# A change to a kernel

A Trainium2 kernel in raw Bass. Each change is traced through the code before it is run; then its result is given, and at the end why.

## The inputs

From the reference program:

~~~python
D_MODEL = 1024
BATCH = 1
SEQ = 512
DEPTH = 2
CTX_LEN = 256
GRID_W = 64
EPS = 1e-6
A_WIDTH = D_MODEL // 4
A_HEADS = 4
A_HEAD_DIM = A_WIDTH // A_HEADS
CHUNK = 128
B_WIDTH = D_MODEL // 2
B_HEADS = 4
B_V_DIM = B_WIDTH // B_HEADS
B_QK_DIM = B_V_DIM // 2
ROPE_AXIS_DIM = B_QK_DIM // 2
ROPE_THETA = 10000.0
Q_BLOCK = 128
C_WIDTH = D_MODEL // 4
C_CONV = 31
MIX_WIDTH = A_WIDTH + B_WIDTH + C_WIDTH
QK_COLS = B_HEADS * 2 * B_QK_DIM
COL_A = 0
COL_Q = COL_A + 2 * A_WIDTH
COL_K = COL_Q + QK_COLS
COL_V = COL_K + QK_COLS
COL_C = COL_V + B_WIDTH
IN_COLS = COL_C + 2 * C_WIDTH
D_FF = ((8 * D_MODEL // 3 + 127) // 128) * 128
FFN_CONV = 3
F32 = jnp.float32
HEAD_DIM = 64
A_HEADS_2 = 8
A_KV_HEADS = 2
A_GROUP = A_HEADS_2 // A_KV_HEADS
B_HEADS_2 = 8
NA_ROWS = 8
NA_COLS = 16
MLA_HEADS = 16
MLA_Q_LORA = 768
MLA_KV_LORA = 256
MLA_NOPE_DIM = 64
MLA_ROPE_DIM = 32
MLA_V_DIM = 64
D_FF_2 = 2816
CONV_WIDTH = 3
N_MOD = 6
DEEPNORM_ALPHA = (2 * DEPTH) ** 0.25
def setup_inputs(seed=0):
    out = dict(first_inputs(seed))
    for name, value in second_inputs(seed + 1).items():
        if name != "x":
            out[name + "_2"] = value
    return out
def setup_inputs(seed=0):
    import zlib
    import numpy as np
    out = dict(_drawn_inputs(seed))
    spreads = {}
    factors = {'ln_v_g': 3.447,
     'ln_v_b': 7.989,
     'b_s': 7.976,
     'q_norm_g': 6.572,
     'k_norm_g': 6.123,
     'subln_g': 2.703,
     'conv_b': 8.0,
     'ln_c_g': 4.355,
     'ln_c_b': 8.0,
     'ffn_conv_b': 5.193,
     'ctx_2': 8.0,
     'c_ctx_2': 4.069,
     'l0_q_gain_2': 8.0,
     'l0_k_gain_2': 8.0,
     'l0_rpb_2': 6.536,
     'l0_ln1_b_2': 2.817,
     'l0_conv_b_2': 8.0,
     'l0_ln2_b_2': 2.819,
     'l1_cq_gain_2': 8.0,
     'l1_ckv_gain_2': 8.0,
     'l1_w_uq_2': 5.805,
     'l1_ln1_b_2': 2.945,
     'l1_conv_b_2': 36.073,
     'l1_ln2_b_2': 2.876}
    for name, (base, spread) in spreads.items():
        noise = np.random.default_rng([zlib.crc32(name.encode()), seed]).standard_normal(out[name].shape)
        drawn = base * np.exp(spread * noise) if base else spread * noise
        out[name] = __import__('jax').numpy.asarray(drawn.astype(out[name].dtype))
    for name, factor in factors.items():
        out[name] = (out[name] * factor).astype(out[name].dtype)
    return out
~~~

## The kernel

This version passes the check below. Parts that the changes do not touch are left out, as marked.

~~~python
import math
from contextlib import ExitStack, contextmanager
import numpy as np
import concourse.bass as bass
from concourse import mybir
ALU = mybir.AluOpType
ACT = mybir.ActivationFunctionType
AX = mybir.AxisListType
F32 = mybir.dt.float32
F32R = mybir.dt.float32r
P = 128
D = 1024
DC = D // P
LAT, CTX = 512, 256
TOK = LAT + CTX
NTC = TOK // P
# ... lines 17 to 29 left out
def shape_constants():
    c = np.zeros((P, CONST_COLS), np.float32)
    rot = np.zeros((2, P, P), np.float32)
# ... lines 33 to 37 left out
        rot[0, k, i] = s
    for i in range(P):
        k, s = (i + 1, -1.0) if i % 2 == 0 else (i - 1, 1.0)
        rot[1, k, i] = s
# ... lines 42 to 64 left out
        self.t0 = None
def spans(toks):
    return [(0, LAT), (LAT, CTX)] if toks == TOK else [(0, toks)]
def build(nc, d, out):
    lin = []
    def add(*a, **k):
        x = Linear(*a, **k)
        x.t0 = sum(y.n for y in lin)
# ... lines 73 to 75 left out
    for blk in range(2):
        for l in range(2):
            L = {"blk": blk, "l": l, "T": LAT if l else TOK}
            T = L["T"]
            if blk == 0:
                src = {n: d[n][l] for n in ("w_mod", "w_in", "w_out", "w_gate", "w_val", "w_down")}
# ... lines 82 to 116 left out
    with ctx:
        base = nc.sbuf_base
        arena = ctx.enter_context(nc.sbuf_tensor("arena", [P, (nc.sbuf_usable_end - base - 64) // 4], F32))
        at = [(base + 31) // 32 * 32]
# ... lines 121 to 128 left out
        X = place("X", [P, DC, TOK])
# ... lines 130 to 133 left out
        big = lambda c: BIG[:, c * TOK:(c + 1) * TOK]
# ... lines 135 to 147 left out
        TMP = [place(f"TMP{i}", [P, TOK]) for i in range(3)]
        CST = place("CST", [P, CONST_COLS])
# ... lines 150 to 158 left out
        ROT32 = CST[64:96, 256:288]
        PSTG = place("PSTG", [P, P], F32, pt0 + 10240)
        ROT = place("ROT", [P, P], F32, pt0 + 10752)
        COS = place("COS", [P, LAT], F32, pt0)
        SIN = place("SIN", [P, LAT], F32, pt0 + LAT * 4)
# ... lines 164 to 170 left out
        assert 8 * CONVW <= 6272 and 6272 + 512 * 7 <= 4 * TOK * 4
        MW = [place(f"MW{i}", [P, DC, 1024], F32, big0 + i * 32768) for i in range(2)]
        BIAS = [place(f"BIAS{i}", [P, 14 * 64], F32, e0 + i * 3584) for i in range(2)]
        VTG = place("VTG", [P, NTC, P], F32, e0 + 2 * 3584)
        KSW = TMP[2]
# ... lines 176 to 178 left out
        KR = place("KR", [P, TOK], F32, r0 + 6 * LAT * 4 + 2 * TOK * 4)
        h0 = r0
        QHD = [place(f"QHD{i}", [P, LAT], F32, h0 + i * LAT * 4) for i in range(2)]
        KHD = [place(f"KHD{i}", [P, TOK], F32, h0 + 4096 + i * TOK * 4) for i in range(2)]
# ... lines 183 to 188 stand in the diff
        STAT, AUX = PS[2], PS[3]
        biasd = nc.dram_tensor("bias_rows", (64, 120 * 64), F32, kind="Internal").ap()
        def sem(name):
            return ctx.enter_context(nc.semaphore(name))
        class S:
# ... lines 194 to 196 left out
            tile_free = sem("tile_free")
# ... lines 198 to 208 left out
            dve_step = sem("dve_step")
# ... lines 210 to 231 left out
            turn_free = sem("turn_free")
            rope_in = sem("rope_in")
            rot_done = sem("rot_done")
            rot_free = sem("rot_free")
# ... lines 236 to 246 left out
            exp_done = sem("exp_done")
            p_ready = sem("p_ready")
            t_done = sem("t_done")
            pt_ready = sem("pt_ready")
            o_done = sem("o_done")
            o_hi = sem("o_hi")
            o_free = sem("o_free")
# ... lines 254 to 268 left out
            hd_ready = sem("hd_ready")
# ... lines 270 to 281 left out
        def positive(value):
            return not isinstance(value, int) or value > 0
        class Walk:
# ... lines 285 to 294 left out
            def seen(self, sem, n=1, lag=0):
                self.taken[sem] = self.taken.get(sem, 0) + n
                return self.value(self.taken, sem) - lag if self.taken[sem] > lag else 0
            def one(self, sem, at=None):
                if at is None:
                    self.made[sem] = self.made.get(sem, 0) + 1
                    at = self.value(self.made, sem)
                self.last = (sem, at)
                return 1
# ... lines 304 to 321 left out
        for li, L in enumerate(layers):
            l, rows = L["l"], []
            if L["blk"] == 0:
                v = lambda n: d[n][l]
                rows = [("b", v("b_mod"), 48), ("g1", v("norm1_g"), 8), ("g2", v("norm2_g"), 8), ("vg", v("ln_v_g"), 2),
# ... lines 327 to 331 left out
            else:
                v = lambda n: d[f"l{l}_{n}_2"]
                rows = [("b", v("b_ada"), 48), ("n1g", v("ln1_g"), 8), ("n1b", v("ln1_b"), 8), ("n2g", v("ln2_g"), 8),
# ... lines 335 to 380 left out
        def _(sp):
            w = Walk(sp)
            def load(x, j, t, s):
# ... lines 384 to 386 left out
                if x.name == "up":
                    gate, val, f0 = x.w
                    src, c0 = (gate, val)[s % 2]
                    f = (j - s) // 2 if isinstance(j, int) else None
                    c = c0 + (f0 + f) * P if f is not None else None
                else:
                    src = x.w
                    c = x.cols[j] if isinstance(j, int) else j * P
                k0 = x.k0 * P
                rows = src[k0:k0 + x.kc * P, :].rearrange("(k p) m -> p k m", p=P)
# ... lines 397 to 399 left out
            def load_up_loop(x):
                gate, val, f0 = x.w
                with w.loop((x.n - 2) // 2, {}) as i:
                    for s in range(2):
                        slot = (x.t0 + s) % 2
                        sp.wait_ge(S.lo_ready, i * 2 + (x.t0 + s - 1))
                        src, c0 = (gate, val)[s]
                        rows = src.rearrange("(k p) m -> p k m", p=P)
# ... lines 408 to 499 left out
        def attention_groups(L):
# ... lines 501 to 509 left out
            elif l == 0:
                for h in range(8):
                    rows = slice(64 * (h % 2), 64 * (h % 2) + 64)
# ... lines 513 to 516 left out
                for h in range(8):
                    rows = slice(64 * (h % 2), 64 * (h % 2) + 64)
# ... lines 519 to 534 left out
        def _(pe):
            w = Walk(pe)
            turns = [0]
            units = [0, 0]
            def mm(o, a, b, start, stop):
                return pe.matmul(o, a, b, start=start, stop=stop)
# ... lines 541 to 553 left out
            def linear(x, hi, lo):
                def body(j, t, s):
                    jj = j if isinstance(j, int) else 0
                    tile(t, x.t0 + s, x.kc, m_of[x.t0 + jj], x.toks[jj], hi, lo)
                tiles(w, x, body, {})
            def turn_tokens(n, first):
                pe.wait_ge(S.x_landed, 16 * first)
                for j in range(n):
                    if before := w.seen(S.in_copied, 1, 2):
                        pe.wait_ge(S.in_copied, before)
# ... lines 564 to 567 left out
                pe.wait_ge(S.in_copied, w.taken[S.in_copied])
                pe.transpose(AUX[:, 0:P], BIG[:, 0:P], IDENT).then_inc(S.in_turned, w.one(S.in_turned))
            def norm(groups, toks, center, chunk, full=True):
                for grp in groups:
# ... lines 572 to 577 left out
                    for k, c in enumerate(grp):
                        if k == 0:
                            if before := w.seen(S.std_ready, 1, 1):
                                pe.wait_ge(S.std_ready, before)
# ... lines 582 to 587 left out
                pe.wait_ge(S.std_ready, w.taken[S.std_ready])
            def turn_chunks(batches):
                for b in batches:
                    if before := w.seen(S.turn_free, 1, 2):
                        pe.wait_ge(S.turn_free, before)
                    ps = (STAT, AUX)[turns[0] % 2]
                    turns[0] += 1
                    for k, (src, n, rows) in enumerate(b):
                        last = pe.transpose(ps[:, k * n:(k + 1) * n], src, IDENT[rows, rows])
                    last.then_inc(S.turned, w.one(S.turned))
            def turns_read():
                if positive(w.taken.get(S.turn_free, 0)):
                    pe.wait_ge(S.turn_free, w.taken.get(S.turn_free, 0))
            def rope(chunks):
                pe.wait_ge(S.rope_landed, 48 * (li + 1))
                for c in chunks:
                    pe.wait_ge(S.rope_in, w.seen(S.rope_in))
# ... lines 605 to 611 stand in the diff
                            pe.wait_ge(S.exp_done, before)
                        ps = PS[(w.taken[S.exp_done] - 1) % 2]
                        q = qt[rows, G["q0"] + u * P:G["q0"] + (u + 1) * P]
                        k0, nk = G["j0"] * P, G["nj"] * P
                        for a in range(0, nk, 512):
                            n = min(512, nk - a)
                            last = mm(ps[:, a:a + n], q, kt[rows, k0 + a:k0 + a + n], True, True)
                        last.then_inc(S.s_done, w.one(S.s_done))
                def turn_p(G, u):
                    pe.wait_ge(S.p_ready, w.seen(S.p_ready))
                    if before := w.seen(S.pt_ready, 1, 1):
                        pe.wait_ge(S.pt_ready, before)
                    src = TMP[G["pslot"][u]]
                    for j in range(G["nj"]):
                        last = pe.transpose(STAT[:, j * P:(j + 1) * P], src[:, j * P:(j + 1) * P], IDENT)
                    last.then_inc(S.t_done, w.one(S.t_done))
                def values(G):
                    pe.wait_ge(S.pt_ready, w.taken[S.pt_ready])
                    if before := w.seen(S.o_free, 1, 2):
                        pe.wait_ge(S.o_free, before)
                    o = o_psum(units[1], G)
                    units[1] += 1
                    for j in range(G["nj"]):
                        last = mm(o, G["v"](G["j0"] + j), PT[:, j, 0:G["nq"]], j == 0, j == G["nj"] - 1)
# ... lines 636 to 646 stand in the diff
                        turn_p(*todo[n - 1])
                pe.wait_ge(S.o_free, w.taken[S.o_free])
                pe.wait_ge(S.pt_ready, w.taken[S.pt_ready])
            pe.wait_ge(S.const_landed, 16)
            pe.wait_ge(S.ones_ready, 1)
            params_seen = 0
            batches_in = 0
            for li, L in enumerate(layers):
# ... lines 655 to 661 left out
                for part, (rows, todo) in enumerate(PARAMS[li][1]):
                    params_seen += sum(2 if cnt < 0 else 1 for _, _, cnt in todo)
                    pe.wait_ge(S.param_landed, 16 * params_seen)
                    if before := w.seen(S.par_copied, 1, 1):
                        pe.wait_ge(S.par_copied, before)
                    pe.transpose(AUX[:, 512:512 + rows], PSTG[0:rows, :], IDENT[0:rows, 0:rows]).then_inc(S.par_turned, w.one(S.par_turned))
                if blk == 0:
                    pe.wait_ge(S.lam_in, w.seen(S.lam_in))
                    mm(AUX[:, 0:2], ONES[0:64, :], LAM[0:64, 0:2], True, True).then_inc(S.lam_done, w.one(S.lam_done))
# ... lines 671 to 684 left out
                if blk == 0:
                    pe.wait_ge(S.tile_free, L["w_in"].t0 + 20)
# ... lines 687 to 690 left out
                    for h in range(4):
                        pe.wait_ge(S.ws_landed, 16 * (4 * l + h + 1))
                        if before := w.seen(S.ws_copied, 1, 1):
                            pe.wait_ge(S.ws_copied, before)
                        if h == 0:
                            turns_read()
                        pe.transpose(AUX[:, 0:P], WSN[:], IDENT).then_inc(S.ws_turned, w.one(S.ws_turned))
                    pe.wait_ge(S.ws_copied, w.taken[S.ws_copied])
                    for c in range(2):
                        if before := w.seen(S.gate_free, 1, 1):
                            pe.wait_ge(S.gate_free, before)
# ... lines 702 to 706 left out
                    pe.wait_ge(S.gate_free, w.taken[S.gate_free])
# ... lines 708 to 716 left out
                elif l == 0:
                    pe.wait_ge(S.tile_free, L["w_in"].t0 + 18)
                    turn_chunks([[(big(c)[:, j * P:(j + 1) * P], P, slice(0, P)) for j in range(NTC)] for c in (5, 14, 15, 16, 17)])
                    turns_read()
                    norm([(c,) for c in (4, 0, 1, 2, 3)], TOK, False, big, full=False)
                    rope((4, 0, 1, 2, 3))
# ... lines 723 to 725 left out
                    softmax_units(todo)
                else:
                    linear(L["w_in"], HH, HL)
                    pe.wait_ge(S.tile_free, L["w_in"].t0 + 9)
                    norm([(0, 1)], TOK, False, lambda c: RCK[:, c, :])
                    norm([range(6)], LAT, False, lambda c: RCQ[:, c, :])
                    pe.wait_ge(S.rope_in, w.seen(S.rope_in))
                    if before := w.seen(S.rot_free, 1, 1):
# ... lines 734 to 769 stand in the diff
                pe.wait_ge(S.tile_free, L["w_out"].t0 + 8)
                norm([range(DC)], T, blk == 1, lambda c: X[:, c, :])
                for half in range(2):
                    if half == 0:
                        pe.wait_ge(S.h_ready, w.seen(S.h_ready, DC))
                    up, dn = L["ffn"][half]
                    linear(up, HH, HL)
                    pe.wait_ge(S.ffn_lo, w.seen(S.ffn_lo, HFF))
                    linear(dn, MH, ML)
                pe.wait_ge(S.tile_free, L["ffn"][1][1].t0 + 8)
# ... lines 780 to 782 left out
            for j in range(LAT // P):
                if before := w.seen(S.out_copied, 1, 2):
                    pe.wait_ge(S.out_copied, before)
# ... lines 786 to 790 left out
        def _(act):
            w = Walk(act)
            turns = [0]
            units = [0, 0]
            EPSB = LAM[:, 7:8]
            def run(o, i, f, name=None, at=None, **k):
                act.wait_ge(*w.last)
                act.activation(o, i, f, **k).then_inc(name, w.one(name, at))
            def split(t, s, kc, m):
# ... lines 800 to 803 left out
                act.activation(SPH[slot][:, 0:kc, 0:m], RAW[slot][:, 0:kc, 0:m], ACT.Copy).then_inc(S.hi_ready, 1)
            def split_next(t, s, x, looped):
                if looped:
                    slot = (s + 1) % 2
                    i, off = looped
                    n = (off + 1) // 2
                    act.wait_ge(S.slab_landed[slot], i * 16 + 16 * (n + 1))
                    act.wait_ge(S.tile_done, t)
                    act.activation(SPH[slot][:, 0:x.kc, :], RAW[slot][:, 0:x.kc, :], ACT.Copy).then_inc(S.hi_ready, 1)
                elif t + 1 < n_tiles:
                    split(t + 1, s + 1, kc_of[t + 1], m_of[t + 1])
            def linear(x, evac, per=None, tail=None):
                def body(j, t, s):
                    looped = None if isinstance(t, int) else (w.i, x.t0 + s)
                    split_next(t, x.t0 + s, x, looped)
                    evac(j, t, x.t0 + s)
                tiles(w, x, body, per or {}, tail or (lambda t: (S.hi_ready, t + 1)))
            def norm(groups, toks, chunk, dim, center=False):
                for grp in groups:
                    for c in grp:
                        if center:
                            act.wait_ge(S.centered, w.seen(S.centered))
                        if before := w.seen(S.sq_used, 1, 2):
                            act.wait_ge(S.sq_used, before)
# ... lines 828 to 831 left out
                    act.wait_ge(S.sq_used, w.taken[S.sq_used])
                    if before := w.seen(S.rs_free, 1, 1):
                        act.wait_ge(S.rs_free, before)
# ... lines 835 to 837 left out
            def make_h():
                for c in range(DC):
                    act.wait_ge(S.h_mid, w.seen(S.h_mid))
                    act.wait_ge(*w.last)
                    act.activation(HH[:, c, 0:w.toks], TMP[c % 2][:, 0:w.toks], ACT.Copy)\
                        .then_inc(S.h_hi, w.one(S.h_hi))
            def mix(c, src, toks):
                act.wait_ge(S.mix_in, w.seen(S.mix_in))
                act.wait_ge(*w.last)
                act.activation(HH[:, c, 0:toks], src[:, 0:toks], ACT.Copy).then_inc(S.mix_hi, w.one(S.mix_hi))
            def read_turns(dsts, n):
                for dst, cnt in dsts:
                    act.wait_ge(S.turned, w.seen(S.turned))
                    ps = (STAT, AUX)[turns[0] % 2]
                    turns[0] += 1
# ... lines 853 to 859 stand in the diff
                        si = w.taken[S.max_ready] - 1
                        s = si % 2
                        if G["kind"] != "near":
                            if positive(len(G["maps"]) == 2 and units[0] or units[0] - 1):
                                act.wait_ge(S.t_done, len(G["maps"]) == 2 and units[0] or units[0] - 1)
                        nk = G["nj"] * P
                        if G["kind"] == "near":
                            act.wait_ge(*w.last)
                            act.activation(TMP[s][:, 0:nk], TMP[s][:, 0:nk], ACT.Exp, bias=SM[:, 2 + s:3 + s], accum_out=SM[:, 4 + s:5 + s])\
                                .then_inc(S.exp_done, w.one(S.exp_done))
                        else:
                            act.wait_ge(*w.last)
                            act.activation(TMP[s][:, 0:nk], PS[s][:, 0:nk], ACT.Exp, bias=SM[:, 2 + s:3 + s], scale=L["scale"], accum_out=SM[:, 4 + s:5 + s])\
                                .then_inc(S.exp_done, w.one(S.exp_done))
                    units[0] += 1
                def read_pt(G, u):
                    act.wait_ge(S.t_done, w.seen(S.t_done))
                    if u == 0:
                        if positive(units[1]):
                            act.wait_ge(S.o_done, units[1])
                    nk = G["nj"]
                    act.wait_ge(*w.last)
                    act.activation(PT[:, 0:nk, u * P:(u + 1) * P], STAT[:, 0:nk * P].rearrange("p (j n) -> p j n", n=P), ACT.Copy)\
                        .then_inc(S.pt_ready, w.one(S.pt_ready))
# ... lines 884 to 895 stand in the diff
                        act.wait_ge(*w.last)
                        act.activation(HH[G["rows"], G["dst"], G["q0"]:G["q0"] + G["nq"]], o_psum(outs[0], G), ACT.Copy)\
                            .then_inc(S.o_hi, w.one(S.o_hi))
                        outs[0] += 1
                    elif 2 <= n and todo[n - 2][1] == todo[n - 2][0]["nq"] // P - 1:
# ... lines 901 to 906 left out
            for li, L in enumerate(layers):
# ... lines 908 to 923 left out
                if blk == 0:
                    act.wait_ge(S.lam_done, w.seen(S.lam_done))
                    act.wait_ge(*w.last)
                    act.activation(LAM[:, 2:4], AUX[:, 0:2], ACT.Exp).then_inc(S.lam_exp, w.one(S.lam_exp))
# ... lines 928 to 932 left out
                if blk == 0:
                    def evac(j, t, s):
# ... lines 935 to 937 left out
                        act.activation(big(c)[:, 0:toks], LIN[s % 2][:, 0:toks], ACT.Gelu_apprx_tanh if c < 4 else ACT.Copy)\
                            .then_inc(S.tile_free, w.one(S.tile_free, t + 1))
# ... lines 940 to 970 left out
                elif l == 0:
                    act.wait_ge(S.bias_filled, 16)
                    def evac(j, t, s):
# ... lines 974 to 976 left out
                        act.activation(big(c), LIN[s % 2][:, 0:TOK], ACT.Copy)\
                            .then_inc(S.tile_free, w.one(S.tile_free, t + 1))
# ... lines 979 to 985 left out
                else:
                    def evac(j, t, s):
                        act.wait_ge(S.tile_done, t + 1)
                        toks = L["w_in"].toks[j]
                        if j < 2:
                            act.wait_ge(*w.last)
                            act.activation(RCK[:, j, :], LIN[s % 2][:, 0:TOK], ACT.Copy)\
                                .then_inc(S.tile_free, w.one(S.tile_free, t + 1))
                        elif j == 2:
                            act.wait_ge(*w.last)
                            act.activation(KR[64:96, :], LIN[s % 2][64:96, 0:TOK], ACT.Copy)\
                                .then_inc(S.tile_free, w.one(S.tile_free, t + 1))
                        else:
                            act.wait_ge(*w.last)
                            act.activation(RCQ[:, j - 3, :], LIN[s % 2][:, 0:LAT], ACT.Copy)\
                                .then_inc(S.tile_free, w.one(S.tile_free, t + 1))
                    linear(L["w_in"], evac)
                    norm([(0, 1)], TOK, lambda c: RCK[:, c, :], 256)
                    for c in range(2):
                        act.wait_ge(S.mix_in, w.seen(S.mix_in))
                        act.wait_ge(*w.last)
                        act.activation(CKH[:, c, :], RCK[:, c, :], ACT.Copy).then_inc(S.mix_hi, w.one(S.mix_hi))
                    norm([range(6)], LAT, lambda c: RCQ[:, c, :], 768)
                    for c in range(6):
                        act.wait_ge(S.mix_in, w.seen(S.mix_in))
# ... lines 1011 to 1020 stand in the diff
                            act.wait_ge(*w.last)
                            act.activation(QHD[h % 2][0:96, :], LIN[s % 2][0:96, 0:LAT], ACT.Copy)\
                                .then_inc(S.tile_free, w.one(S.tile_free, t + 1))
                        def ekv(j, t, s):
                            act.wait_ge(S.tile_done, t + 1)
                            act.wait_ge(*w.last)
                            act.activation(KHD[h % 2][0:64, :], LIN[s % 2][0:64, 0:TOK], ACT.Copy)\
                                .then_inc(S.act_step, w.one(S.act_step))
                            act.wait_ge(*w.last)
                            act.activation(VHD[h % 2][64:128, :], LIN[s % 2][64:128, 0:TOK], ACT.Copy)\
# ... lines 1031 to 1043 stand in the diff
                        act.activation(X[:, c, 0:T], X[:, c, 0:T], ACT.Copy, scale=DEEPNORM_ALPHA)\
                            .then_inc(S.alpha_done, w.one(S.alpha_done))
                linear(L["w_out"], lambda j, t, s: None)
                act.wait_ge(S.x_done, w.seen(S.x_done))
                norm([range(DC)], T, lambda c: X[:, c, :], D, blk == 1)
                w.toks = T
                make_h()
                if blk == 1:
                    for c in range(DC):
                        act.wait_ge(*w.last)
                        act.activation(X[:, c, 0:T], X[:, c, 0:T], ACT.Copy, scale=DEEPNORM_ALPHA)\
# ... lines 1055 to 1075 left out
        def _(dve):
# ... lines 1077 to 1079 left out
            def tt(o, a, b, op, name=None, at=None):
                dve.wait_ge(*w.last)
                dve.tensor_tensor(o, a, b, op).then_inc(name, w.one(name, at))
            def ts(o, a, s1, s2, op0, op1=None, name=None, at=None):
                dve.wait_ge(*w.last)
                if op1 is None:
                    dve.tensor_scalar(o, a, s1, None, op0).then_inc(name, w.one(name, at))
# ... lines 1087 to 1095 left out
            def linear(x, evac, per=None, tail=None):
                def body(j, t, s):
                    if not isinstance(t, int):
                        split(t + 1, (x.t0 + s + 1) % 2, x.kc, P)
                    elif t + 1 < n_tiles:
                        split(t + 1, (t + 1) % 2, kc_of[t + 1], m_of[t + 1])
                    evac(j, t, x.t0 + s)
                tiles(w, x, body, per or {}, tail)
            def norm(groups, toks, chunk, dim, apply, center=False):
                RS = TMP[2]
                for grp in groups:
# ... lines 1107 to 1114 left out
                    dve.reciprocal(RS[:, 0:toks], RS[:, 0:toks]).then_inc(S.dve_step, w.one(S.dve_step))
# ... lines 1116 to 1118 left out
            def make_h(toks, normed, which, A, B):
# ... lines 1120 to 1124 left out
                for c in range(DC):
                    t = TMP[c % 2]
                    src = X[:, c, 0:toks]
                    if normed is not None:
                        dve.wait_ge(*w.last)
                        dve.tensor_tensor(t[:, 0:toks], src, normed[:, 0:toks], ALU.mult)\
                            .then_inc(S.dve_step, w.one(S.dve_step))
                        dve.wait_ge(*w.last)
                        src = t[:, 0:toks]
                    sp = spans(toks)
                    for n, (a, k) in enumerate(sp):
                        done = S.h_mid if n == len(sp) - 1 else S.dve_step
                        dve.wait_ge(*w.last)
                        dve.tensor_scalar(t[:, a:a + k], src[:, a:a + k], A(n, c), B(n, c), ALU.mult, ALU.add)\
                            .then_inc(done, w.one(done))
                    if c:
                        lo(c - 1)
                lo(DC - 1)
            def mix_lo(c, src, toks):
                dve.wait_ge(S.mix_hi, w.seen(S.mix_hi))
# ... lines 1145 to 1162 stand in the diff
                        si = w.taken[S.s_done] - 1
                        s, nk = si % 2, G["nj"] * P
                        src = PS[s][:, 0:nk]
                        if G["kind"] == "near":
                            if u == 0:
                                dve.wait_ge(S.bias_landed[G['h'] % 2], 32 * (G["h"] // 2 + 1))
                            if positive(units[0] - 1):
                                dve.wait_ge(S.t_done, units[0] - 1)
                            b = BIAS[G["h"] % 2][:, (6 - 2 * u) * 64:(6 - 2 * u) * 64 + LAT]
                            dve.wait_ge(*w.last)
                            dve.scalar_tensor_tensor(out=TMP[s][:, 0:LAT], in0=PS[s][:, 0:LAT], scalar=L["scale"], in1=b, op0=ALU.mult, op1=ALU.add)\
                                .then_inc(S.bias_free, w.one(S.bias_free))
                            dve.wait_ge(*w.last)
                            dve.tensor_scalar(TMP[s][:, LAT:nk], PS[s][:, LAT:nk], L["scale"], None, ALU.mult)\
                                .then_inc(S.dve_step, w.one(S.dve_step))
                            dve.wait_ge(*w.last)
                            src = TMP[s][:, 0:nk]
                        dve.wait_ge(*w.last)
                        dve.tensor_reduce(SM[:, s:s + 1], src, AX.X, ALU.max).then_inc(S.dve_step, w.one(S.dve_step))
                        dve.wait_ge(*w.last)
                        dve.tensor_scalar(SM[:, 2 + s:3 + s], SM[:, s:s + 1], -1.0 if G["kind"] == "near" else -L["scale"], None, ALU.mult)\
                            .then_inc(S.max_ready, w.one(S.max_ready))
                    units[0] += 1
                def weights(G, u):
                    slots = []
                    for m, _ in enumerate(G["maps"]):
                        dve.wait_ge(S.exp_done, w.seen(S.exp_done))
# ... lines 1190 to 1192 left out
                        dve.reciprocal(SM[:, 6 + s:7 + s], SM[:, 4 + s:5 + s]).then_inc(S.dve_step, w.one(S.dve_step))
# ... lines 1194 to 1203 left out
                    dve.tensor_scalar(SM[:, 6 + s1:7 + s1], SM[:, 6 + s1:7 + s1], LAM[:, 5:6], None, ALU.mult)\
                        .then_inc(S.dve_step, w.one(S.dve_step))
                    dve.wait_ge(*w.last)
                    dve.tensor_scalar(TMP[s][:, 0:nk], TMP[s][:, 0:nk], SM[:, 6 + s:7 + s], None, ALU.mult)\
                        .then_inc(S.dve_step, w.one(S.dve_step))
                    dve.wait_ge(*w.last)
                    dve.scalar_tensor_tensor(out=TMP[s][:, 0:nk], in0=TMP[s1][:, 0:nk], scalar=SM[:, 6 + s1:7 + s1], in1=TMP[s][:, 0:nk], op0=ALU.mult, op1=ALU.add)\
                        .then_inc(S.p_ready, w.one(S.p_ready))
                def output(G):
                    o = o_psum(outs[0], G)
                    outs[0] += 1
                    if blk == 0:
                        dve.wait_ge(S.o_done, w.seen(S.o_done))
                        dve.wait_ge(*w.last)
                        dve.tensor_copy(big(G["dst"])[:, G["q0"]:G["q0"] + G["nq"]], o).then_inc(S.o_free, w.one(S.o_free))
                    else:
                        dve.wait_ge(S.o_hi, w.seen(S.o_hi))
                        cols = slice(G["q0"], G["q0"] + G["nq"])
                        dve.wait_ge(*w.last)
# ... lines 1223 to 1234 stand in the diff
                def evac(j, t, s):
                    dve.wait_ge(S.tile_done, t + 1)
                    sp = spans(T)
                    for n, (a, k) in enumerate(sp):
                        g = MOD[:, n, which * 8 + j:which * 8 + j + 1] if isinstance(j, int) else MOD[:, n, bass.ds(j + which * 8, 1)]
                        xc = chunk_ap(X, j, slice(a, a + k))
                        last = n == len(sp) - 1
                        dve.wait_ge(*w.last)
                        done = S.tile_free if last else S.dve_step
                        dve.scalar_tensor_tensor(out=xc, in0=LIN[s % 2][:, a:a + k], scalar=g, in1=xc, op0=ALU.mult, op1=ALU.add)\
                            .then_inc(done, w.one(done, t + 1 if last else None))
                linear(x, evac, {S.dve_step: 2 * (len(spans(T)) - 1)}, lambda t: (S.tile_free, t))
            dve.memset(LAM[:], EPS).then_inc(S.eps_ready, w.one(S.eps_ready))
            split(0, 0, kc_of[0], m_of[0])
            for li, L in enumerate(layers):
                blk, l, T = L["blk"], L["l"], L["T"]
                for part, (rows, _) in enumerate(PARAMS[li][1]):
                    dve.wait_ge(S.par_turned, w.seen(S.par_turned))
                    dve.wait_ge(*w.last)
                    dve.tensor_copy(PCOL[:, part, 0:rows], AUX[:, 512:512 + rows]).then_inc(S.par_copied, w.one(S.par_copied))
                dve.wait_ge(*w.last)
                if blk == 0:
                    dve.wait_ge(*w.last)
                    dve.tensor_tensor(LAM[:, 0:1], par(li, "lq1"), par(li, "lk1"), ALU.mult)\
                        .then_inc(S.dve_step, w.one(S.dve_step))
# ... lines 1260 to 1264 left out
                    dve.tensor_tensor(LAM[:, 4:5], LAM[:, 3:4], LAM[:, 2:3], ALU.subtract)\
                        .then_inc(S.dve_step, w.one(S.dve_step))
# ... lines 1267 to 1269 left out
                    dve.tensor_scalar(LAM[:, 5:6], LAM[:, 4:5], -lam_init, None, ALU.add)\
                        .then_inc(S.dve_step, w.one(S.dve_step))
                dve.wait_ge(S.mod_group, w.seen(S.mod_group, MODG))
                part, r = PARAMS[li][0]["b"]
                for n in range(2):
                    dve.wait_ge(*w.last)
                    dve.tensor_tensor(MOD[:, n, :], STAT[:, 0:96].rearrange("p (m v) -> p v m", v=2)[:, n, :], PCOL[:, part, r:r + 48], ALU.add)\
                        .then_inc(S.dve_step, w.one(S.dve_step))
# ... lines 1278 to 1427 left out
                else:
# ... lines 1429 to 1438 left out
                    for c in range(2):
                        dve.wait_ge(S.mix_hi, w.seen(S.mix_hi))
                        dve.wait_ge(*w.last)
                        dve.tensor_tensor(CKL[:, c, :], RCK[:, c, :], CKH[:, c, :].bitcast(F32), ALU.subtract)\
                            .then_inc(S.dve_step, w.one(S.dve_step))
                    norm([range(6)], LAT, cq, 768, gain_of(cq, "cqg", LAT))
                    for c in range(6):
                        dve.wait_ge(S.mix_hi, w.seen(S.mix_hi))
                        dve.wait_ge(*w.last)
                        dve.tensor_tensor(CQL[:, c, :], RCQ[:, c, :], CQH[:, c, :].bitcast(F32), ALU.subtract)\
                            .then_inc(S.dve_step, w.one(S.dve_step))
# ... lines 1450 to 1452 left out
                    rot = slice(64, 96)
                    rtab = (RTB[:, 0, :], RTB[:, 1, :])
                    rope([0], rot, rtab, lambda c: KR[:, :])
                    dve.wait_ge(*w.last)
                    for b in range(2):
                        dve.wait_ge(*w.last)
                        dve.tensor_copy(KHD[b][rot, :], KR[rot, :]).then_inc(S.dve_step, w.one(S.dve_step))
                    dve.wait_ge(*w.last)
# ... lines 1461 to 1481 stand in the diff
                if blk == 1:
                    dve.wait_ge(S.alpha_done, w.seen(S.alpha_done, DC))
                residual(L["w_out"], 2, T)
                dve.wait_ge(S.tile_free, L["w_out"].t0 + 8)
# ... lines 1486 to 1490 left out
                def postnorm(gn, bn):
                    def apply(grp, RS):
                        for c in grp:
                            dve.wait_ge(*w.last)
                            dve.tensor_tensor(X[:, c, 0:T], X[:, c, 0:T], RS[:, 0:T], ALU.mult)\
                                .then_inc(S.dve_step, w.one(S.dve_step))
                            dve.wait_ge(*w.last)
                            dve.tensor_scalar(X[:, c, 0:T], X[:, c, 0:T], par(li, gn, c), par(li, bn, c), ALU.mult, ALU.add)\
                                .then_inc(S.dve_step, w.one(S.dve_step))
# ... lines 1500 to 1507 left out
                for half in range(2):
                    up, dn = L["ffn"][half]
                    f0 = half * HFF
                    def gate_or_val(j, t, s):
# ... lines 1512 to 1514 left out
                        if (s - up.t0) % 2 == 0:
# ... lines 1516 to 1518 left out
                            dve.tensor_scalar(g[:, 0:T], ps[:, 0:T], tap(1), par(li, "fb", f + f0), ALU.mult, ALU.add)\
                                .then_inc(S.dve_step, w.one(S.dve_step))
# ... lines 1521 to 1578 left out
~~~

## The check

Each version is built for the chip and then run in the instruction-level simulator with its race detector on. The run must end, and the outputs must be finite and agree with the reference within bounds. A version can fail by a data race, a semaphore race, a deadlock, NaN or inf, wrong values, a read of memory that it has not written, or a refusal by the build. The simulator fills memory that was never written with NaN and refuses most reads of bytes that still belong to an earlier tile.

## Change 1, to the kernel above

~~~diff
--- before.py
+++ after.py
@@ -183,6 +183,7 @@
         VHD = [place(f"VHD{i}", [P, TOK], F32, h0 + 4096 + 8 * TOK + i * TOK * 4) for i in range(2)]
         RTB = place("RTB", [P, 2, LAT], F32, vt0)
         VTH = [place(f"VTH{i}", [P, NTC, 64], F32, vt0 + 8 * LAT + i * NTC * 256) for i in range(2)]
+        ROTT = TMP[2]
         assert 4096 + 16 * TOK <= 6 * LAT * 4 + 2 * TOK * 4
         PS = [bank(f"PS{i}") for i in range(4)]
         LIN = PS[0:2]
@@ -605,7 +606,7 @@
                     if before := w.seen(S.rot_free, 1, 1):
                         pe.wait_ge(S.rot_free, before)
                     mm(AUX[:, 0:LAT], ROT[:], big(c)[:, 0:LAT], True, True).then_inc(S.rot_done, w.one(S.rot_done))
-            def softmax_units(todo, before_unit=None):
+            def softmax_units(todo, before_unit=None, with_unit=None):
                 def scores(G, u):
                     for qt, kt, rows in G["maps"]:
                         if before := w.seen(S.exp_done, 1, 2):
@@ -636,11 +637,13 @@
                     last.then_inc(S.o_done, w.one(S.o_done))
                 for n in range(len(todo) + 2):
                     if n < len(todo):
+                        G, u = todo[n]
                         if before_unit:
-                            before_unit(*todo[n])
-                        G, u = todo[n]
+                            before_unit(G, u)
                         G.setdefault("pslot", {})[u] = w.taken.get(S.exp_done, 0) % 2
-                        scores(*todo[n])
+                        scores(G, u)
+                        if with_unit:
+                            with_unit(G, u)
                     if 2 <= n and todo[n - 2][1] == todo[n - 2][0]["nq"] // P - 1:
                         values(todo[n - 2][0])
                     if 1 <= n <= len(todo):
@@ -734,36 +737,54 @@
                         pe.wait_ge(S.rot_free, before)
                     mm(AUX[64:96, 0:LAT], ROT32, KR[64:96, 0:LAT], True, True).then_inc(S.rot_done, w.one(S.rot_done))
                     pe.wait_ge(S.kr_ready, w.seen(S.kr_ready))
-                    def head(G, u):
-                        if u:
-                            return
-                        h = G["h"]
-                        if positive(w.taken.get(S.exp_done, 0)):
-                            pe.wait_ge(S.exp_done, w.taken.get(S.exp_done, 0))
+                    def project(h):
+                        n = w.taken.get(S.exp_done, 0)
                         xq, xkv = L["heads"][h]
+                        if positive(n - 1) and h:
+                            pe.wait_ge(S.exp_done, n - 1)
                         linear(xq, CQH, CQL)
+                        if h:
+                            pe.wait_ge(S.exp_done, n)
                         linear(xkv, CKH, CKL)
+                    def rotate(h):
                         pe.wait_ge(S.rope_in, w.seen(S.rope_in))
-                        if before := w.seen(S.rot_free, 1, 1):
-                            pe.wait_ge(S.rot_free, before)
-                        if positive(w.taken.get(S.o_free, 0)):
-                            pe.wait_ge(S.o_free, w.taken.get(S.o_free, 0))
-                        mm(AUX[64:96, 0:LAT], ROT32, QHD[h % 2][64:96, :], True, True).then_inc(S.rot_done, w.one(S.rot_done))
-                        pe.wait_ge(S.rot_free, w.taken[S.rot_free])
-                        pe.wait_ge(S.tile_free, xkv.t0 + 1)
-                        if positive(w.taken.get(S.pt_ready, 0)):
-                            pe.wait_ge(S.pt_ready, w.taken.get(S.pt_ready, 0))
-                        if before := w.seen(S.turn_free, 1, 1):
-                            pe.wait_ge(S.turn_free, before)
-                        turns[0] += 1
+                        if h:
+                            pe.wait_ge(S.o_free, w.taken[S.o_free])
+                        mm(AUX[64:96, 512 * (h % 2):512 * (h % 2) + LAT], ROT32, QHD[h % 2][64:96, :], True, True)\
+                            .then_inc(S.rot_done, w.one(S.rot_done))
+                    def turn_v(h):
+                        pe.wait_ge(S.rot_free, w.seen(S.rot_free, 1))
+                        pe.wait_ge(S.tile_free, L["heads"][h][1].t0 + 1)
+                        o = 512 * (h % 2)
                         for j in range(NTC):
-                            last = pe.transpose(STAT[:, j * 64:(j + 1) * 64], VHD[h % 2][64:128, j * P:(j + 1) * P],
+                            last = pe.transpose(AUX[:, o + j * 64:o + (j + 1) * 64], VHD[h % 2][64:128, j * P:(j + 1) * P],
                                                 IDENT[64:128, 64:128])
                         last.then_inc(S.turned, w.one(S.turned))
-                        pe.wait_ge(S.turn_free, w.taken[S.turn_free])
-                        pe.wait_ge(S.hd_ready, w.seen(S.hd_ready))
+                    def before_scores(G, u):
+                        h = G["h"]
+                        if u == 0:
+                            pe.wait_ge(S.hd_ready, w.seen(S.hd_ready))
+                            pe.wait_ge(S.turn_free, w.seen(S.turn_free))
+                        elif h < 15:
+                            if u == 1:
+                                pe.wait_ge(S.tile_free, L["heads"][h + 1][0].t0 + 1)
+                            elif u == 2:
+                                pe.wait_ge(S.tile_free, L["heads"][h + 1][1].t0 + 1)
+                    def next_head(G, u):
+                        h = G["h"] + 1
+                        if h < 16:
+                            if u == 0:
+                                project(h)
+                            elif u == 2:
+                                rotate(h)
+                            elif u == 3:
+                                turn_v(h)
+                    assert L["heads"][0][0].t0 % 2 == 1
+                    project(0)
+                    rotate(0)
+                    turn_v(0)
                     todo, groups = attention_groups(L)
-                    softmax_units(todo, head)
+                    softmax_units(todo, before_scores, next_head)
                 if blk == 0:
                     pe.wait_ge(S.mix_ready, w.seen(S.mix_ready, 8))
                 linear(L["w_out"], HH, HL)
@@ -853,7 +874,7 @@
                     act.wait_ge(*w.last)
                     act.activation(dst, ps[:, 0:cnt * n].rearrange("p (j n) -> p j n", n=n), ACT.Copy)\
                         .then_inc(S.turn_free, w.one(S.turn_free))
-            def softmax_units(todo, before_unit=None):
+            def softmax_units(todo, with_unit=None):
                 def exps(G, u):
                     for m, _ in enumerate(G["maps"]):
                         act.wait_ge(S.max_ready, w.seen(S.max_ready))
@@ -884,12 +905,12 @@
                     if u == G["nq"] // P - 1:
                         units[1] += 1
                 for n in range(len(todo) + 2):
-                    if n < len(todo):
-                        if before_unit:
-                            before_unit(*todo[n])
-                        exps(*todo[n])
                     if 1 <= n <= len(todo):
                         read_pt(*todo[n - 1])
+                    if n < len(todo):
+                        exps(*todo[n])
+                        if with_unit:
+                            with_unit(*todo[n])
                     if 2 <= n and todo[n - 2][1] == todo[n - 2][0]["nq"] // P - 1 and blk == 1:
                         G = todo[n - 2][0]
                         act.wait_ge(S.o_done, w.seen(S.o_done))
@@ -1011,10 +1032,7 @@
                         act.wait_ge(*w.last)
                         act.activation(CQH[:, c, :], RCQ[:, c, :], ACT.Copy).then_inc(S.mix_hi, w.one(S.mix_hi))
                     act.wait_ge(S.kr_ready, w.seen(S.kr_ready))
-                    def head(G, u):
-                        if u:
-                            return
-                        h = G["h"]
+                    def read_projections(h):
                         xq, xkv = L["heads"][h]
                         def eq(j, t, s):
                             act.wait_ge(S.tile_done, t + 1)
@@ -1031,13 +1049,22 @@
                                 .then_inc(S.tile_free, w.one(S.tile_free, t + 1))
                         linear(xq, eq)
                         linear(xkv, ekv)
+                    def read_v(h):
                         act.wait_ge(S.turned, w.seen(S.turned))
-                        turns[0] += 1
                         act.wait_ge(*w.last)
-                        act.activation(VTH[h % 2][:, :, :], STAT[:, 0:NTC * 64].rearrange("p (j n) -> p j n", n=64), ACT.Copy)\
+                        o = 512 * (h % 2)
+                        act.activation(VTH[h % 2][:, :, :], AUX[:, o:o + NTC * 64].rearrange("p (j n) -> p j n", n=64), ACT.Copy)\
                             .then_inc(S.turn_free, w.one(S.turn_free))
+                    def next_head(G, u):
+                        if G["h"] < 15:
+                            if u == 0:
+                                read_projections(G["h"] + 1)
+                            elif u == 3:
+                                read_v(G["h"] + 1)
+                    read_projections(0)
+                    read_v(0)
                     todo, groups = attention_groups(L)
-                    softmax_units(todo, head)
+                    softmax_units(todo, next_head)
                 if blk == 1:
                     for c in range(DC):
                         act.wait_ge(*w.last)
@@ -1145,18 +1172,18 @@
                 dve.wait_ge(*w.last)
                 dve.tensor_tensor(HL[:, c, 0:toks], src[:, 0:toks], HH[:, c, 0:toks].bitcast(F32), ALU.subtract)\
                     .then_inc(S.mix_ready, w.one(S.mix_ready))
-            def rope(chunks, rows=slice(0, P), tabs=(COS, SIN), src=big):
+            def rope(chunks, rows=slice(0, P), tabs=(COS, SIN), src=big, at=0, tmp=TMP[0]):
                 for c in chunks:
                     x = src(c)[rows, 0:LAT]
                     dve.wait_ge(S.rot_done, w.seen(S.rot_done))
                     dve.wait_ge(*w.last)
-                    dve.tensor_tensor(TMP[0][rows, 0:LAT], AUX[rows, 0:LAT], tabs[1][rows, 0:LAT], ALU.mult)\
+                    dve.tensor_tensor(tmp[rows, 0:LAT], AUX[rows, at:at + LAT], tabs[1][rows, 0:LAT], ALU.mult)\
                         .then_inc(S.rot_free, w.one(S.rot_free))
                     dve.wait_ge(*w.last)
                     dve.tensor_tensor(x, x, tabs[0][rows, 0:LAT], ALU.mult).then_inc(S.dve_step, w.one(S.dve_step))
                     dve.wait_ge(*w.last)
-                    dve.tensor_tensor(x, x, TMP[0][rows, 0:LAT], ALU.add).then_inc(S.dve_step, w.one(S.dve_step))
-            def softmax_units(todo, before_unit=None, finish=None):
+                    dve.tensor_tensor(x, x, tmp[rows, 0:LAT], ALU.add).then_inc(S.dve_step, w.one(S.dve_step))
+            def softmax_units(todo, with_unit=None):
                 def maxima(G, u):
                     for m, _ in enumerate(G["maps"]):
                         dve.wait_ge(S.s_done, w.seen(S.s_done))
@@ -1223,12 +1250,12 @@
                         dve.tensor_tensor(HL[G["rows"], G["dst"], cols], o, HH[G["rows"], G["dst"], cols].bitcast(F32), ALU.subtract)\
                             .then_inc(S.o_free, w.one(S.o_free))
                 for n in range(len(todo) + 2):
-                    if n < len(todo):
-                        if before_unit:
-                            before_unit(*todo[n])
-                        maxima(*todo[n])
                     if 1 <= n <= len(todo):
                         weights(*todo[n - 1])
+                    if n < len(todo):
+                        maxima(*todo[n])
+                        if with_unit:
+                            with_unit(*todo[n])
                     if 2 <= n and todo[n - 2][1] == todo[n - 2][0]["nq"] // P - 1:
                         output(todo[n - 2][0])
             def residual(x, which, T):
@@ -1461,21 +1488,26 @@
                     dve.memset(SM[:, 11:12], 0.0).then_inc(S.kr_ready, w.one(S.kr_ready))
                     dve.wait_ge(*w.last)
                     dve.memset(SM[:, 10:11], 0.0).then_inc(S.kr_ready, w.one(S.kr_ready))
-                    def head(G, u):
-                        if u:
-                            return
-                        h = G["h"]
-                        xq, xkv = L["heads"][h]
-                        linear(xq, lambda j, t, s: None)
-                        dve.wait_ge(S.tile_free, xq.t0 + 1)
+                    def split_next(h):
+                        for x in L["heads"][h]:
+                            linear(x, lambda j, t, s: None)
+                    def query(h):
+                        dve.wait_ge(S.tile_free, L["heads"][h][0].t0 + 1)
                         dve.wait_ge(*w.last)
                         dve.memset(SM[:, 12:13], 0.0).then_inc(S.rope_in, w.one(S.rope_in))
-                        linear(xkv, lambda j, t, s: None)
-                        rope([0], rot, rtab, lambda c: QHD[h % 2][:, :])
+                        rope([0], rot, rtab, lambda c: QHD[h % 2][:, :], 512 * (h % 2), ROTT)
                         dve.wait_ge(*w.last)
                         dve.memset(SM[:, 13:14], 0.0).then_inc(S.hd_ready, w.one(S.hd_ready))
+                    def next_head(G, u):
+                        if G["h"] < 15:
+                            if u == 0:
+                                split_next(G["h"] + 1)
+                            elif u == 2:
+                                query(G["h"] + 1)
+                    split_next(0)
+                    query(0)
                     todo, groups = attention_groups(L)
-                    softmax_units(todo, head)
+                    softmax_units(todo, next_head)
                 if li < 3:
                     dve.wait_ge(*w.last)
                     dve.memset(SM[:, 8:9], 0.0).then_inc(S.rope_free, w.one(S.rope_free))
~~~

### Trace

1. The hunks, in the diff's order.
 - `ROTT = TMP[2]`: a new name for an existing SBUF tile.
 - PE `softmax_units`: adds `with_unit`, called after `scores` and before `values` and `turn_p`.
 - PE layer blk 1, l 1: `head` becomes `project`, `rotate`, `turn_v`, `before_scores` and `next_head`. It touches LIN (PS[0], PS[1]), AUX halves at `512 * (h % 2)`, and exp_done, tile_free, o_free, rot_free, turned, turn_free, hd_ready.
 - ACT `softmax_units`: `read_pt(n-1)` moves ahead of `exps(n)`, and `with_unit` follows `exps`.
 - ACT heads: `read_projections` and `read_v`, with VTH filled from AUX instead of STAT.
 - DVE `rope`: gains `at` and `tmp`.
 - DVE `softmax_units`: `weights(n-1)` moves ahead of `maxima(n)`; `before_unit` and `finish` go.
 - DVE heads: `split_next` and `query`.

2. ROTT. Does TMP[2] hold live data during the heads? Softmax uses `TMP[s]` with s = 0 or 1, and DVE `norm` has `RS = TMP[2]`, finished before the heads. In `rope` the product is written to `tmp[rows, 0:LAT]` before the later `ALU.add` reads it, and rows 64:96 match in every operand. The new name is written before it is read, on the same engine with `dve.wait_ge(*w.last)` between. Closed.

3. AUX halves. `at:at + LAT` is 0:512 or 512:1024, and V takes `o + 384` columns, so each stays in one 2 KiB bank (512 fp32). Order for head h: `rotate` waits o_free at its full taken count; `turn_v` waits `w.seen(S.rot_free, 1)`, so DVE has read the rotation; u == 0 of head h waits turn_free, so ACT has read V before `values(h-1)` runs at iteration 4h+1. The Trainium skill says two engines in one bank and quadrant at once raise an error; these waits separate them. The body of `o_psum` is left out, but the o_free wait covers either half of AUX.

4. Counts. Old code took rot_free once per head with lag 1 and then waited for the taken value; new code takes one per head with lag 0, giving the same total. turn_free is taken once per head at u == 0, against one `read_v`. `turns[0] += 1` is dropped on both PE and ACT, so their parities still agree. hd_ready is one per head on both sides.

5. LIN against scores. Each head has 4 units (LAT / 128), so unit k = 4h+u uses PS[k % 2] if the earlier exp_done total is even; the left-out group list settles that, though every printed `range(8)` and two-map layer points to even. `assert L["heads"][0][0].t0 % 2 == 1` puts xq in LIN[1] and xkv in LIN[0]. `project(h)` runs after unit 4(h-1), whose scores sit in PS[0]. The wait for `n - 1` frees PS[1] and the wait for `n` frees PS[0]. Units u = 1 and u = 2 then wait tile_free. No overwrite there.

6. Buffers. QHD[h % 2] is rewritten by ACT after `exps(4(h-1))`, which follows s_done of that unit and hence every score of head h-2. VTH[h % 2] is rewritten after `turned` from `turn_v(h)`, issued on PE after `values(h-2)` at iteration 4(h-1)+1. The Trainium skill says MATMULs complete in program order, so that closes it.

7. Start-up by hand. Let N be the exp_done total before this layer. `project(0)` skips the exp_done waits; ACT `read_projections(0)` and DVE `split_next(0)` feed it; `rotate(0)` gets rope_in from `query(0)`; `turn_v(0)` gets rot_free; `read_v(0)` follows.
 Iteration 0: PE issues scores(0), so taken is N+1; `project(1)` waits N for xq, then N+1 for xkv. ACT has no `read_pt` (n = 0), runs exps(0) after maxima(0), and exp_done reaches N+1. Then ACT runs `read_projections(1)`. It proceeds.

8. Iterations 1 to 3. At n = 1, PE waits tile_free for xq, issues scores(1), has no `next_head` action for u = 1, and issues turn_p(0). ACT `read_pt(0)` gets its t_done and runs exps(1). At n = 2, PE issues scores(2), then `rotate(1)` waits rope_in. DVE reaches `query(1)` after weights(1), which needs exp_done of unit 1 only, and maxima(2), which needs s_done of unit 2. So rotate passes, and turn_p(1) then releases ACT's `read_pt(1)`. At n = 3, `turn_v(1)` needs rot_free and an old tile_free, then turn_p(2) follows; ACT takes `read_pt(2)`, exps(3), `read_v(1)`. All pass.

9. Iteration 4 (h = 1, u = 0). Can ACT reach exps(4) while PE is inside `project(2)`?
 PE order: `scores(G, u)` for unit 4, taken = N+5; `with_unit(G, u)` → `project(2)`; only afterwards `turn_p(*todo[n - 1])` for unit 3. Inside `project(2)`, n = N+5. The wait for N+4 passes since exps(3) ran. After `linear(xq, CQH, CQL)`, PE stops at `pe.wait_ge(S.exp_done, n)`, exp_done ≥ N+5, which only exps of unit 4 can provide.
 ACT order: `if 1 <= n <= len(todo): read_pt(*todo[n - 1])` comes first, so `read_pt` of unit 3 starts with `act.wait_ge(S.t_done, w.seen(S.t_done))`. That needs the transpose from turn_p(3), which stands on PE after `project(2)`. `exps(*todo[n])` comes after `read_pt` in ACT's stream.
 So PE waits for exps(4), ACT waits for turn_p(3), and each stands behind the other's wait.

10. Is there any escape? exp_done is incremented only in `exps`, once per map, and this layer has reached N+4 after units 0 to 3. t_done is incremented only by `turn_p`, which for unit 3 is issued solely at n = 4. PE waits are in its own program order, so turn_p cannot overtake. DVE cannot help: weights(3) and maxima(4) complete, and `split_next(2)` at most waits as well. The `positive(n - 1) and h` guard covers only the first wait; the second is unconditional for h = 2. Iteration 0 escaped only because it had no earlier unit to transpose.

11. The remaining reorder in other layers. There PE has no `with_unit`; scores(n) then turn_p(n-1) are issued without needing exps(n). With two maps, scores(n) needs exps of n-1 only. ACT's `read_pt(n-1)` then exps(n) and DVE's weights(n-1) then maxima(n) are consistent. Whether a left-out caller still passes `finish` cannot be seen.

12. Weighing: buffers, banks and counts close. The cycle at the second head, unit 0, between `pe.wait_ge(S.exp_done, n)` in `project(2)` and ACT's t_done wait in `read_pt` of unit 3 is met on every schedule, before any output is produced. The forecast is a deadlock.

Verdict before the run: it deadlocks (chance of passing: 3 in 100).

### Result

The version deadlocked.

~~~text
DeadlockException: Deadlock detected!
simulate(): machine quiescent with 7 timeline(s) still parked — deadlock:
  Core 0: ACT waits for PE, PE waits for ACT.
  The program has branches, so an instruction said to be still to come may never run.
  Core 0: ACT is stuck at I-17022 (EventSemaphore, just before kernel.py:903): t_done (Sem155) is 139 and must be >= 140. PE I-11578 (Matmult, kernel.py:627) would add 1, but comes 20 instructions after I-11557, where PE is stuck; 60 more instructions would add to it.
  Core 0: PE is stuck at I-11557 (EventSemaphore, just before kernel.py:541): exp_done (Sem153) is 180 and must be >= 181. ACT I-17027 (Activation, kernel.py:893) would add 1, but comes 3 instructions after I-17022, where ACT is stuck; 59 more instructions would add to it.
  Core 0: SP is stuck at I-720 (DMACopy, kernel.py:400): lo_ready (Sem101) is 276 and must be >= 277. DVE I-23868 (TensorTensor, kernel.py:1121) would add 1, but DVE is stuck at it; 46 more instructions would add to it.
  Core 0: PL is stuck at I-25377 (EventSemaphore, just after kernel.py:489): barrier_Pool_Activation_PE_DVE_SP_gather (Sem96) is 0 and must be >= 4. SP I-25374 (Drain, just after kernel.py:420) would add 1, but comes 90 instructions after I-720, where SP is stuck; 3 more instructions would add to it.
  Core 0: DVE is stuck at I-23868 (TensorTensor, kernel.py:1121): hi_ready (Sem100) is 276 and must be >= 277. ACT I-17030 (Activation, kernel.py:825) would add 1, but comes 5 instructions after I-17022, where ACT is stuck; 46 more instructions would add to it.
~~~

## Trying a fix

Step 9 found it: PE stands in `project(2)` with `exp_done` at 180 of 181, ACT in `read_pt` of unit 3 with `t_done` at 139 of 140. The PE loop must issue `turn_p` for the previous unit before `with_unit`, as ACT and DVE now expect.

~~~diff
--- before.py
+++ after.py
@@ -643,10 +643,10 @@
                         G.setdefault("pslot", {})[u] = w.taken.get(S.exp_done, 0) % 2
                         scores(G, u)
-                        if with_unit:
-                            with_unit(G, u)
                     if 2 <= n and todo[n - 2][1] == todo[n - 2][0]["nq"] // P - 1:
                         values(todo[n - 2][0])
                     if 1 <= n <= len(todo):
                         turn_p(*todo[n - 1])
+                    if n < len(todo) and with_unit:
+                        with_unit(*todo[n])
                 pe.wait_ge(S.o_free, w.taken[S.o_free])
                 pe.wait_ge(S.pt_ready, w.taken[S.pt_ready])
~~~

`turn_p(3)` needs only `weights(3)` and an older `pt_ready`, so `read_pt`, the exponentials of unit 4 and then `project(2)` can follow. No count changes. `values` runs only at u == 1, where `next_head` does nothing, so the order on AUX stays; STAT belongs to `turn_p` alone. The left-out bodies of `o_psum`, `tile` and the splits, reached by later heads for the first time, are the remaining risk, and a modest one. Chance of passing: 88 in 100.

The patched version passed the check.

The run confirms that all sixteen heads complete with values within bounds, in the simulator and not on a chip. The patch cures the fault and gives up issuing `project`, `rotate` and `turn_v` ahead of the previous unit's `turn_p`. Putting ACT's `exps` back ahead of `read_pt`, as before the change, would also break this cycle, since `exps` of unit 4 asks only for a `t_done` of 139; that was not run. "as ACT and DVE now expect" holds for ACT alone: DVE waits for `t_done` only for "near" groups. "`values` runs only at u == 1" omits the last group, after all units.

## Why change 1 failed

The deciding rule, from the code and the message, is that no engine passes its own unmet wait, so a wait must not stand ahead of an instruction that its supplier needs first. Before the change, `head` ran ahead of the unit's scores and its `exp_done` wait asked only for exponentials of earlier units, and ACT issued `exps` ahead of `read_pt`. A chip would hang too (not run): the Trainium skill's page on debugging hangs names unsatisfiable semaphore waits as a cause.

The trace in hindsight. The forecast was right. Steps 9 and 10 decided it, and both hold.

Step 5 rested on the left-out group list for an even N; the message's numbers make N 176, which settles it. Step 11's doubt about `finish` is settled, since the build completed and earlier layers ran. Step 3 leaned on the unprinted `o_psum` and `bank`, and step 2 left out the alias `KSW = TMP[2]`, whose uses are not printed. The failing run stopped at the second head, so it does not test those buffers for later heads; the patched version's check ran over them, in the simulator only.

To carry over. When work for the next unit is slotted into one engine's softmax loop and another engine's loop is reordered, list both queues for the second round onward, and check that no wait stands ahead of the instruction the other engine needs before it can satisfy that wait.
